# A change to a kernel

A Trainium2 kernel in raw Bass. Each change is traced through the code before it is run; then its result is given, and at the end why.

## The inputs

From the reference program:

~~~python
D_MODEL = 1024
BATCH = 1
SEQ = 512
DEPTH = 1
DEC_BATCH = 8
DEC_SEQ = 8
PAST_LEN = 2048
PAGE_SIZE = 128
M_HEADS = 4
M_HEAD_DIM = 128
M_WIDTH = M_HEADS * M_HEAD_DIM
M_CHUNK = 64
CONV_WIDTH = 4
QK_WIDTH = 2 * M_WIDTH
A_HEADS = 4
A_HEAD_DIM = 128
A_GROUP_WIDTH = A_HEADS * A_HEAD_DIM
WINDOWS = (128, 512, 2048)
DILATIONS = (1, 4, 16)
N_GROUPS = 3
A_OUT_WIDTH = A_GROUP_WIDTH
IN_SPLITS = (QK_WIDTH, M_WIDTH, M_WIDTH, M_HEADS, M_HEADS) + (A_GROUP_WIDTH,) * (3 * N_GROUPS) + (D_MODEL, D_MODEL)
D_IN = sum(IN_SPLITS)
P_HEADS = 8
P_QDIM = 256
P_HALF = P_QDIM // 2
P_NKEYS = 128
P_EXPERTS = P_NKEYS * P_NKEYS
P_TOPK = 16
P_TOKEN_BLOCK = 256
RMS_EPS = 1e-6
kernel_name = 'hybrid_mlstm_dilated_attn_peer_step'
~~~

The reference program's inputs, by name, type and shape:

~~~text
x_prompt: float32 [1, 512, 1024]
x_sample: float32 [8, 8, 1024]
cache_win0_kv: float32 [1, 8, 128, 2, 4, 128]
cache_win1_kv: float32 [1, 8, 512, 2, 4, 128]
cache_win2_kv: float32 [1, 8, 2048, 2, 4, 128]
state_mlstm_C: float32 [1, 8, 4, 128, 128]
state_mlstm_n: float32 [1, 8, 4, 128]
state_mlstm_m: float32 [1, 8, 4]
state_conv: float32 [1, 8, 3, 1024]
c_prompt: float32 [1, 1024]
c_sample: float32 [8, 1024]
w_ada: float32 [1, 1024, 6144]
b_ada: float32 [1, 6144]
g_pre1: float32 [1, 1024]
g_post1: float32 [1, 1024]
g_pre2: float32 [1, 1024]
g_post2: float32 [1, 1024]
w_in: float32 [1, 1024, 8712]
conv_w: float32 [1, 4, 1024]
conv_b: float32 [1, 1024]
b_igate: float32 [1, 4]
b_fgate: float32 [1, 4]
mh_norm_g: float32 [1, 512]
w_a: float32 [1, 512, 1024]
w_b: float32 [1, 512, 1024]
w_out: float32 [1, 1024, 1024]
peer_wq: float32 [1, 1024, 2048]
peer_k1: float32 [1, 128, 128]
peer_k2: float32 [1, 128, 128]
peer_u: float32 [1, 16384, 1024]
peer_v: float32 [1, 16384, 1024]
~~~

## The kernel

This version passes the check below. Parts that the changes do not touch are left out, as marked.

~~~python
from contextlib import ExitStack
import numpy as np
import concourse.bass as bass
from concourse import mybir
F32 = mybir.dt.float32
U32 = mybir.dt.uint32
ALU = mybir.AluOpType
ACT = mybir.ActivationFunctionType
AX = mybir.AxisListType.X
P = 128
D = 1024
KD = D // P
SEQ = 512
PT = SEQ // P
NS, LS = 8, 8
TS = NS * LS
T = SEQ + TS
TH = T // 2
H = 4
G = 3
WINDOWS = (128, 512, 2048)
DILATIONS = (1, 4, 16)
RES = (1, 4, 8)
# ... lines 24 to 27 left out
SLOTS = PH * TOPK
# ... lines 29 to 32 left out
CHUNK = 512
# ... lines 34 to 43 left out
HALF = SEQ // 2
# ... lines 45 to 52 left out
def key_cols(i):
    parity, half = parity_of(i)
    near, own = (2 + half) * P, (1 + half) * P
    return [(0, half * P, near, 0), (1, parity * HALF, own, near), (2, parity * HALF, own, near + own)]
NKMAX = max(sum(n for _, _, n, _ in key_cols(i)) for i in range(PT))
def constants():
# ... lines 59 to 64 left out
    row = np.arange(P)
    smask = np.zeros((P, 2, G * (P + TS)), np.float32)
    for q in range(2):
        own = q * 4 + (row // LS) % 4
        at = row % LS
        for g in range(G):
# ... lines 71 to 73 left out
            new = (own[:, None] == seq[None, :]) & (dist >= 0) & (dist % DILATIONS[g] == 0)
# ... lines 75 to 80 left out
    carry[0:SEQ:P] = 0.0
    carry[SEQ::LS] = 0.0
    restart = np.zeros(T)
    restart[SEQ::LS] = NEG
# ... lines 85 to 104 left out
def placed(nc, name, shape, offset):
    return nc.alloc_sbuf_tensor_at(name, shape, F32, offset=offset)
# ... lines 107 to 119 left out
        self.eng, self.sem, self.n = eng, sem, 0
# ... lines 121 to 124 left out
class FirstInput:
    FIRST = 3
    STAT, ROOT, PIECE, FOLD = 0, 2, 6, 7
    QUARTER = T // 4
    PAIRS = KD // 2
    def __init__(self, nc, k, d, ctx, at_pieces, at_small):
        self.k, self.d = k, d
        sb = lambda n, s: ctx.enter_context(nc.sbuf_tensor(n, s, F32))
        self.w = placed(nc, "ada_w", [P, KD, KD, 2 * P], at_pieces)
        self.part = placed(nc, "ada_part", [P, 2, 2 * P], at_small)
        self.mean = placed(nc, "ada_mean", [P, T], at_small + 2048)
        self.ones = placed(nc, "ada_ones", [P, 32], at_small + 2048 + 4 * T)
        self.pick = placed(nc, "ada_pick", [P, 4, P], at_small + 2048 + 4 * T + 128)
        self.rt, self.rs = (placed(nc, name, [P, self.QUARTER], at_small + 4224 + 4 * T + 4 * self.QUARTER * n)
                            for n, name in enumerate(("ada_rt", "ada_rs")))
# ... lines 140 to 144 left out
        self.ready = [k.sem(f"ada_w_ready{c}") for c in range(KD)]
# ... lines 146 to 153 left out
    def load(self, sp, w):
        d, half = self.d, KD // 2
        sp.dma_start(self.cT[:], d["cT"]).then_inc(self.s_c, 16)
        for n in range(2):
            cs = slice(n * half, (n + 1) * half)
            sp.dma_start(self.k.hT[:, cs, :], d["xT"][:, cs, :]).then_inc(self.s_x[n], 16)
        for c in range(KD):
            sp.dma_start(self.w[:, c], d["w_ada_in"][c]).then_inc(self.ready[c], 16)
            if c % 2:
                sp.dma_start(w[:, c - 1:c + 1, :], d["w_attn_qk"][0][:, c - 1:c + 1, :]).then_inc(self.qk_ready[c // 2], 16)
    def constants(self, act):
        k, d = self.k, self.d
        for dst, src in ((self.fold9, "c_fold9"), (self.bcol, "b_ada"), (self.gcol, "g_pre1")):
            act.dma_start(dst[:], d[src]).then_inc(self.s_const, 16)
        for dst, src in ((k.ident, "c_ident"), (k.sel, "c_sel"), (k.block, "c_block"), (k.fold, "c_fold"), (k.iota, "c_iota")):
            act.dma_start(dst[:], d[src]).then_inc(k.s_const, 16)
# ... lines 170 to 177 left out
    def sums(self, pe):
        Q = self.QUARTER
        pe.wait_ge(self.s_ones, 2)
        for at, (c, done) in enumerate(((0, self.s_sqa), (2, self.s_sqd), (4, self.s_sqa), (6, self.s_sqd))):
            pe.wait_ge(done, at // 2 + 1)
# ... lines 183 to 194 left out
    def piece(self, pe, c):
        pe.wait_ge(self.ready[c], 16)
# ... lines 197 to 225 left out
    def prompt(self, act, c):
# ... lines 227 to 229 left out
        act.activation(k.hT[:, c, 0:SEQ], k.hT[:, c, 0:SEQ], ACT.Identity, scale=k.scale1[:, c, 0:1],
# ... lines 231 to 234 left out
    def modulation(self, dve, c):
        k = self.k
        dve.wait_ge(self.s_fold, c + 1)
        src = self.k.ps[:, self.FOLD, :]
        dve.tensor_scalar(k.shift1[:, c, :], src[:, 0:NC], self.bcol[:, 0, c:c + 1], None, ALU.add)
        dve.tensor_scalar(k.scale1[:, c, :], src[:, NC:2 * NC], self.bcol[:, 1, c:c + 1], self.gcol[:, c:c + 1], ALU.add,
                          ALU.mult).then_inc(self.s_scale, 1)
    def sample(self, dve, chain, c):
        k = self.k
        x = k.hT[:, c, SEQ:T].rearrange("p (s l) -> p s l", s=NS)
# ... lines 245 to 248 left out
class LateModulation:
    CHUNKS = 4 * D // CHUNK
    SLOTS = 1
    BANK = 7
    def __init__(self, nc, k, d, ctx):
        sb = lambda n, s: ctx.enter_context(nc.sbuf_tensor(n, s, F32, side="right"))
        self.k, self.d = k, d
        self.ring = sb("late_ring", [P, self.SLOTS, KD, CHUNK])
        self.bias, self.gain = sb("late_bias", [P, D]), sb("late_gain", [P, D])
        self.rows = sb("late_rows", [P, D])
        self.ready = [k.sem(f"late_w_ready{r}") for r in range(self.SLOTS)]
        self.s_mm, self.s_in, self.s_taken, self.s_rows, self.s_out = (
            k.sem("late_" + n) for n in ("mm", "in", "taken", "rows", "out"))
    def load(self, sp, chunks):
        for w in chunks:
            if w >= self.SLOTS:
                sp.wait_ge(self.s_mm, w - self.SLOTS + 1)
            sp.dma_start(self.ring[:, w % self.SLOTS], self.d["w_ada"][w]).then_inc(
                self.ready[w % self.SLOTS], 16)
# ... lines 268 to 270 left out
    def product(self, pe, w):
        pe.wait_ge(self.ready[w % self.SLOTS], 16 * (w // self.SLOTS + 1))
        if w >= 4:
            pe.wait_ge(self.s_taken, w // 4)
        for c in range(KD):
            for j in range(4):
                mm = pe.matmul(self.k.ps[32 * j:32 * j + 32, self.BANK, (w % 4) * P:(w % 4 + 1) * P], self.k.cs[:, c, :],
                               self.ring[:, w % self.SLOTS, c, j * P:(j + 1) * P], start=c == 0, stop=c == KD - 1)
# ... lines 279 to 287 left out
        if half == 0:
            dve.tensor_tensor(rows[:, o:mid], rows[:, o:mid], gain[:, o:mid], ALU.mult).then_inc(self.s_rows, 1)
        else:
            dve.scalar_tensor_tensor(rows[:, o:mid], rows[:, o:mid], 1.0, gain[:, o:mid], ALU.add,
                                     ALU.mult).then_inc(self.s_rows, 1)
            dve.tensor_tensor(rows[:, mid:], rows[:, mid:], gain[:, mid:], ALU.mult).then_inc(self.s_rows, 1)
    def store(self, sp):
        sp.wait_ge(self.s_rows, 3)
        for j in range(4):
            dst = self.d["rows"].rearrange("n a (w j x) -> n (a w) j x", w=2, j=4)[:, :, j, :]
            sp.dma_start(dst, self.rows[32 * j:32 * j + NC, :].rearrange("n (w x) -> n w x", x=P)).then_inc(self.s_out, 16)
        sp.wait_ge(self.s_out, 64)
        rows = self.d["rows"].rearrange("n j x -> n (j x)")
        sp.dma_start(self.d["rows_of"][0:P], rows[0].partition_broadcast(P)).then_inc(self.s_out, 16)
        for s in range(NS):
            at = P + s * LS
            sp.dma_start(self.d["rows_of"][at:at + LS], rows[1 + s].partition_broadcast(LS)).then_inc(self.s_out, 16)
def weight_ring(nc, k, name, ctx, slots, side=None):
    ring = Shared()
    ring.w = ctx.enter_context(nc.sbuf_tensor(name + "_ring", [P, slots, KD, CHUNK], F32, side=side))
    ring.ready = [k.sem(f"{name}_w_ready{r}") for r in range(slots)]
    ring.slots, ring.loaded = slots, 0
    return ring
def attention_projections(nc, k, d, a, held, late, first):
# ... lines 312 to 318 stand in the diff
            else:
                row = row.rearrange("p (c q) -> p c q", c=2)
                act.activation(row[:, :, 0:TH // 2], by_parity(halves[0]), ACT.Copy)
                act.activation(row[:, :, TH // 2:HALF], by_parity(halves[1][:, 0:SEQ - TH]), ACT.Copy)
            return act.activation(k.qkS[:, H * n + j, :], halves[1][:, SEQ - TH:], ACT.Copy)
        jobs.append(("feature", d["w_attn_qk"][n], take))
    for g in range(G):
        def take(act, j, r, res, g=g):
            return act.activation(a.v[:, j, g, :], res, ACT.Copy)
        jobs.append(("token", d["w_attn_v"][g], take))
    units = []
    for n, (kind, _, _) in enumerate(jobs):
        units += [(n, j) for j in range(CHUNK // P if kind == "feature" else NCH)]
    last_unit = {}
    for u, (n, _) in enumerate(units):
        last_unit[n] = u
    folded = [u for u, (n, j) in enumerate(units) if jobs[n][0] == "token" and j == PT]
    ps, hT = k.ps, k.hT
    def banks(u):
        return (4, 5) if u == 2 else (u % 2, 2 + u % 2)
    wring, ready, slots = held.w, held.ready, held.slots
    s_mm, s_ev, s_half, s_whole = (k.sem(f"ap_{n}") for n in ("mm", "taken", "half", "whole"))
    with nc.Block() as block:
        @block.gpsimd
        def _(pool):
            first.fill(pool)
            for u in range(len(units) - 3):
                pool.wait_ge(s_mm, u + 1)
                for _ in range(1 + u % 2):
                    dst, src = k.rolls.pop()
                    pool.dma_start(dst, src).then_inc(k.s_roll, 16)
        @block.sync
        def _(sp):
            first.load(sp, wring[:, 0])
            for n in range(1, slots):
                sp.dma_start(wring[:, n], jobs[n][1]).then_inc(ready[n], 16)
            a.masks.load(sp)
            late.load(sp, range(1))
            late.load_rows(sp)
            for n in range(slots, len(jobs)):
                sp.wait_ge(s_mm, last_unit[n - slots] + 1)
                late.load(sp, range(n - slots + 1, n - slots + 2))
                sp.dma_start(wring[:, n % slots], jobs[n][1]).then_inc(ready[n % slots], 16)
# ... lines 362 to 368 stand in the diff
                sp.wait_ge(s_ev, last_unit[2 * G + g] + 1)
                sp.dma_start(d["v_p"][g], a.v[:, :, g, :]).then_inc(a.s_kv, 16)
        @block.tensor
        def _(pe):
            def feature(u, j, w, c):
                on = dict(start=c == 0, stop=c == KD - 1)
                left, right = banks(u)
                pe.matmul(ps[:, left, 0:TH], w[:, c, j * P:(j + 1) * P], hT[:, c, 0:TH], **on)
                return pe.matmul(ps[:, right, 0:TH], w[:, c, j * P:(j + 1) * P], hT[:, c, TH:T], **on)
            first.sums(pe)
            pe.wait_ge(first.s_cs, 1)
            pe.wait_ge(first.s_silu, 1)
            first.piece(pe, 0)
            first.spread(pe)
            pe.wait_ge(first.s_const, 48)
            first.folded(pe, 0)
            for c in range(KD):
                if c + 1 < KD:
                    first.piece(pe, c + 1)
                pe.wait_ge(first.qk_ready[c // 2], 16)
                pe.wait_ge(first.s_prompt, c + 1)
                pe.wait_ge(first.s_sample, c + 1)
                for u in range(first.FIRST):
                    mm = feature(u, u, wring[:, 0], c)
# ... lines 393 to 396 left out
            for u in range(first.FIRST, len(units)):
                n, j = units[u]
                if j == 0:
                    pe.wait_ge(ready[n % slots], 16 * (n // slots + (n % slots > 0)))
# ... lines 401 to 422 left out
        def _(dve):
# ... lines 424 to 445 left out
            for f, u in enumerate(folded):
# ... lines 447 to 455 left out
        def _(act):
# ... lines 457 to 474 left out
            for u, (n, j) in enumerate(units):
# ... lines 476 to 488 left out
class Masks:
    def __init__(self, nc, k, d, ctx):
        self.d = d
        self.tile = ctx.enter_context(nc.sbuf_tensor("pa_masks", [P, 2 * NATIVE + 2 * HALF], F32))
        self.loaded = k.sem("pa_masks")
    def load(self, sp):
        sp.dma_start(self.tile[:], self.d["c_masks"]).then_inc(self.loaded, 16)
# ... lines 496 to 498 left out
class MlstmProjections:
    SLOTS = 2
    BANK = 6
    WIDE = CHUNK // 2
    def __init__(self, nc, k, d, m, ctx):
        self.k, self.m = k, m
        self.ring = ctx.enter_context(nc.sbuf_tensor("mp_ring", [P, self.SLOTS, KD, self.WIDE], F32))
        self.ready = [k.sem(f"mp_w_ready{r}") for r in range(self.SLOTS)]
# ... lines 507 to 510 left out
        for load in range(self.loads):
            self.pieces += [(load, j) for j in range(4 if load < 4 else NCH)]
            self.last.append(len(self.pieces))
        self.done_pe = self.done_act = 0
    def load(self, sp, loads):
        for n in loads:
            if n >= self.SLOTS:
                sp.wait_ge(self.s_mm, self.last[n - self.SLOTS])
            sp.dma_start(self.ring[:, n % self.SLOTS], self.weights[n]).then_inc(self.ready[n % self.SLOTS], 16)
    def product(self, pe, count):
        for u in range(self.done_pe, self.done_pe + count):
            n, j = self.pieces[u]
            if j == 0:
                pe.wait_ge(self.ready[n % self.SLOTS], 16 * (n // self.SLOTS + 1))
            if u >= 2:
                pe.wait_ge(self.s_taken, u - 1)
            w, hT, bank = self.ring[:, n % self.SLOTS], self.k.hT, self.BANK + u % 2
# ... lines 528 to 530 left out
                    mm = pe.matmul(self.k.ps[:, bank, 0:TH], w[:, c, j // 2 * P:(j // 2 + 1) * P],
                                   hT[:, c, j % 2 * TH:(j % 2 + 1) * TH], **on)
                else:
                    mm = pe.matmul(self.k.ps[0:tile_rows(j), bank, 0:self.WIDE], hT[:, c, tile_cols(j)], w[:, c, :], **on)
            mm.then_inc(self.s_mm, 1)
        self.done_pe += count
    def take(self, act, count):
        m = self.m
        for u in range(self.done_act, self.done_act + count):
            n, j = self.pieces[u]
            res = self.k.ps[:, self.BANK + u % 2, :]
            act.wait_ge(self.s_mm, u + 1)
            if n < 4:
                b = 2 * n + j // 2
                if j % 2 == 0:
                    ins = act.activation(m.raw[:, b, CW - 1:CW - 1 + TH], res[:, 0:TH], ACT.Copy)
                else:
                    act.activation(m.raw[:, b, CW - 1 + TH:CW - 1 + SEQ], res[:, 0:SEQ - TH], ACT.Copy)
                    out = m.rawS[:, b].rearrange("p (s l) -> p s l", s=NS)[:, :, CW - 1:CW - 1 + LS]
                    ins = act.activation(out, res[:, SEQ - TH:TH].rearrange("p (s l) -> p s l", s=NS), ACT.Copy)
            else:
                r, first = tile_rows(j), n % 2 * H // 2
                ins = act.activation(m.v[0:r, j, first:first + H // 2, 0:P],
                                     res[0:r, 0:self.WIDE].rearrange("p (h n) -> p h n", n=P), ACT.Copy)
# ... lines 555 to 561 stand in the diff
        prob = placed(nc, "pa_prob", [P, 2, NKMAX], k.keep)
        probT = placed(nc, "pa_probT", [P, 2, NKMAX], k.keep + 8 * NKMAX)
        mx = sb("pa_mx", [P, N, 4])
        nb = sb("pa_nb", [P, N])
        den = sb("pa_den", [P, N])
        rden = sb("pa_rden", [P, N])
        s_s, s_max, s_exp, s_norm, s_t, s_te, s_pv, s_o, s_chain = (
            k.sem("pa_" + n) for n in ("scores", "max", "exp", "norm", "turned", "turned_taken", "pv",
                                       "out", "chain"))
        ps = k.ps
        flat = ps[:, 3:6, :].rearrange("p b n -> p (b n)")
        pv = ps[:, 5, CHUNK - P:]
        mp = MlstmProjections(nc, k, d, m, ctx)
        first_pieces = [1] * 10 + [0] * 6
        with nc.Block() as block:
            @block.sync
            def _(sp):
                mp.load(sp, range(mp.SLOTS))
                sp.dma_start(d["v_p"][G - 1], a.v[:, :, G - 1, :]).then_inc(a.s_kv, 16)
# ... lines 581 to 586 stand in the diff
                for s in range(N):
                    pool.wait_ge(s_t, s + 1)
                    for _ in range(min(3 if s % 2 else 2, len(k.rolls))):
                        dst, src = k.rolls.pop()
                        pool.dma_start(dst, src).then_inc(k.s_roll, 16)
            @block.tensor
            def _(pe):
                def scores(s):
                    i, h = steps[s]
                    if s >= 1:
# ... lines 597 to 604 stand in the diff
                    if s + 1 < N:
                        scores(s + 1)
                    mp.product(pe, first_pieces[s])
                    pe.wait_ge(s_norm, s + 1)
                    if s >= 1:
                        pe.wait_ge(s_o, s)
                    nk = sum(n for _, _, n, _ in key_cols(i)) // P
                    for b in range(nk):
                        mm = pe.transpose(flat[:, b * P:(b + 1) * P], prob[:, s % 2, b * P:(b + 1) * P], k.ident[:])
                    mm.then_inc(s_t, 1)
                    mp.product(pe, 1)
                    pe.wait_ge(s_te, s + 1)
                    b = 0
                    for g, first, n, _ in key_cols(i):
                        for t in range(first // P, (first + n) // P):
                            mm = pe.matmul(pv, a.v[:, t, g, h * P:(h + 1) * P],
                                           probT[:, s % 2, b * P:(b + 1) * P], start=b == 0, stop=b == nk - 1)
                            b += 1
                    mm.then_inc(s_pv, 1)
            @block.vector
            def _(dve):
                chain = Chain(dve, s_chain)
                dve.wait_ge(a.masks.loaded, 16)
                for s, (i, h) in enumerate(steps):
                    dve.wait_ge(s_s, s + 1)
# ... lines 630 to 644 left out
            def _(act):
                def turned(s):
                    i, h = steps[s]
# ... lines 648 to 658 left out
                    parity, half = parity_of(i)
                    out = by_parity(k.oaT[:, h, half * HALF:(half + 1) * HALF])[:, parity, :]
                    act.activation(out, pv, ACT.Copy).then_inc(s_o, 1)
                for s, (i, h) in enumerate(steps):
                    nk = sum(n for _, _, n, _ in key_cols(i))
                    act.wait_ge(s_max, s + 1)
                    act.activation(prob[:, s % 2, 0:nk], prob[:, s % 2, 0:nk], ACT.Exp, bias=nb[:, s:s + 1],
                                   scale=SCALE, accum_out=den[:, s:s + 1]).then_inc(s_exp, 1)
                    if s >= 1:
                        turned(s - 1)
                turned(N - 1)
class SampleAttention:
    UNITS = ([(0, 0)] + [(1, r) for r in range(RES[1])], [(2, r) for r in range(4)], [(2, r) for r in range(4, RES[2])])
    PARTS = len(UNITS)
    ALL = sum(UNITS, [])
    NW = len(ALL) * H
    NZ = 2
    SR = 3
    QUADS = 2
    AQ = NS // QUADS
    QT = AQ * LS
    OLD, NEW = G * P, G * TS
    SCORES, NEWS = 5, 7
    TURNED, OUT, SUMS = 5, 7, 3
# ... lines 683 to 689 stand in the diff
        self.pN = sb("sa_pN", [TS, self.QUADS * G, P])
        self.pT = sb("sa_pT", [P, self.QUADS * G, P])
# ... lines 692 to 698 stand in the diff
            k.sem("sa_" + n) for n in ("zero", "mask", "used", "spread", "news", "max", "exp", "norm", "turned", "taken",
                                       "chain", "out"))
        self.jobs = [(v, s, part) for v in range(2) for s in range(NS) for part in range(self.PARTS)]
    def load(self, sp, jobs):
        d, ring = self.d, self.ring
        for n in jobs:
            v, s, part = self.jobs[n]
            slot = self.slot(n)
            if n > self.SR:
                sp.wait_ge(self.s_used, n - self.SR + 1)
            units = self.UNITS[part]
            small, large = ("vcacheA", "vcacheB") if v else ("kcacheA", "kcacheB")
            src = d[small][s] if part == 0 else d[large][s][:, (part - 1) * 4 * H * P:part * 4 * H * P]
            sp.dma_start(ring[:, slot, 0:len(units) * H * P], src).then_inc(self.ready[slot], 16)
    def slot(self, n):
        return (n - 1) % self.SR
    def zero(self, pool):
        end = self.NW * self.QT
        pool.memset(self.spread[:, 0, end:], 0.0).then_inc(self.s_zero, 1)
        pool.memset(self.spread[:, 0, 0:end], 0.0)
        pool.memset(self.spread[:, 1:], 0.0).then_inc(self.s_zero, 1)
    def places(self, n, g):
        QT = self.QT
        o = [u[0] for u in self.ALL].index(g) * H * QT + QT - LS
# ... lines 723 to 731 left out
    def lay(self, dve, n):
# ... lines 733 to 739 left out
        for g in range(G):
            if n < NS:
                src = self.k.qkS[:, 2 * g * H:(2 * g + 1) * H, s * LS:(s + 1) * LS]
            else:
                src = self.pT[:, s // self.AQ * G + g, :].rearrange("p (h n) -> p h n", h=H)[:, :, a * LS:(a + 1) * LS]
            ins = dve.tensor_copy(self.places(n, g), src.rearrange("p h (j r) -> p r h j", r=RES[g]))
# ... lines 746 to 766 left out
    def product_part(self, pe, n, part):
        ps, QT = self.k.ps, self.QT
        v, s = divmod(n, NS)
        q = s // self.AQ
        job, units = n * self.PARTS + part, self.UNITS[part]
        if part == 0:
            pe.wait_ge(self.s_spread, n + 1)
        if job == 0:
            pe.wait_ge(self.k.s_ahead, 16)
            keys = self.ahead
        else:
            slot = self.slot(job)
            self.arrived[slot] += 16
            pe.wait_ge(self.ready[slot], self.arrived[slot])
            keys = self.ring[:, slot, :]
        w = H * sum(len(u) for u in self.UNITS[:part])
        for u, (g, r) in enumerate(units):
            last = s % self.AQ == self.AQ - 1 and r == RES[g] - 1 and (v == 0 or g == G - 1)
            for h in range(H):
# ... lines 786 to 788 left out
                mm = pe.matmul(o, self.spread[:, n % self.NZ, at:at + QT], keys[:, (u * H + h) * P:(u * H + h + 1) * P],
# ... lines 790 to 793 left out
        smask, ps, sc, OLD, NEW = self.smask, self.k.ps, self.sc, self.OLD, self.NEW
# ... lines 795 to 823 left out
        ps, pN = self.k.ps, self.pN
# ... lines 825 to 849 left out
    def take_out(self, act):
        k, QT = self.k, self.QT
        act.wait_ge(self.s_turned, 2)
        for q in range(self.QUADS):
            ins = act.activation(k.oaT[:, :, SEQ + q * QT:SEQ + (q + 1) * QT],
# ... lines 855 to 866 left out
CG_LOADS = NS * SampleAttention.PARTS
def conv_and_gates(nc, k, d, m, sa):
    RAWS = NS * (CW - 1 + LS)
    with ExitStack() as ctx:
        sb = lambda n, s, dt=F32: ctx.enter_context(nc.sbuf_tensor(n, s, dt))
# ... lines 872 to 880 left out
        ig, fg, lf, e, bb = (placed(nc, "cg_" + n, [H, T], k.keep + 4 * T * j)
                             for j, n in enumerate(("ig", "fg", "lf", "e", "b")))
        mt = carry
        WIDE = CHUNK // 2
        ow = placed(nc, "cg_ow", [P, KD, WIDE], k.keep + 4 * T * 5)
        s_wg, ow_ready, s_om, s_ot = k.sem("cg_wg_ready"), k.sem("cg_ow_ready"), k.sem("cg_o_mm"), k.sem("cg_o_taken")
        mprev = sb("cg_mprev", [H, PT + NS])
        mlast = sb("cg_mlast", [H, PT + NS])
        s_in, s_st, s_gm, s_gt, s_lf, s_f, s_cv, s_silu, s_rows, s_exp, s_tr, s_chain, s_out, s_new, s_mn, s_sc = (
            k.sem("cg_" + n) for n in ("in", "state", "gate_mm", "gate_taken", "logf", "f_abs", "conv", "silu", "rows",
                                       "exp", "turned", "chain", "out", "new", "mnew", "kscale"))
        s_one, s_zero = k.sem("cg_act"), k.sem("cg_rows_zero")
        ps = k.ps
        FIRST_HALVES = (2, 2, 1, 1, 1, 1, 1, 1)
        SECOND = len(FIRST_HALVES)
        HEADS_ORDER = tuple(range(H, 2 * H)) + tuple(range(H))
        def row_of(kind):
            return m.rows[32 * kind:32 * kind + H]
        def rows(t):
            return t[:, 0:SEQ].rearrange("h (c t) -> h c t", c=PT), t[:, SEQ:T].rearrange("h (s l) -> h s l", s=NS)
        with nc.Block() as block:
            @block.sync
            def _(sp):
                sp.dma_start(wg[:], d["w_gates"]).then_inc(s_wg, 16)
# ... lines 905 to 911 stand in the diff
                sp.wait_ge(s_om, NCH)
                sp.dma_start(ow[:], d["w_mlstm"][7]).then_inc(ow_ready, 16)
                for dst, src in ((m.tri[:], "c_tri"), (m.stri[:], "c_stri"), (m.mhg[:], "mh_norm_g")):
                    sp.dma_start(dst, d[src]).then_inc(m.s_const, 16)
                sa.load(sp, range(SECOND + sa.SR, CG_LOADS - sa.PARTS))
                sp.wait_ge(s_mn, 2)
                sp.dma_start(d["m_new"], m.new[:]).then_inc(m.s_new, 16)
                sp.wait_ge(s_new, 2)
                sp.dma_start(d["conv_p"], newp[:]).then_inc(s_out, 16)
                sp.dma_start(d["conv_s"], news[:]).then_inc(s_out, 16)
                sp.dma_start(sa.smask[:].rearrange("p q n -> p (q n)"), d["c_smask"]).then_inc(sa.s_mask, 16)
                sa.load(sp, range(CG_LOADS - sa.PARTS, CG_LOADS))
                sp.wait_ge(s_out, 32)
            @block.gpsimd
            def _(pool):
                sa.zero(pool)
                pool.memset(m.rows, 0.0).then_inc(s_zero, 1)
                pool.memset(m.v[:, :, :, P:WITH], 1.0)
                for at, b in enumerate(HEADS_ORDER[0:H]):
                    pool.wait_ge(s_silu, at + 1)
                    pool.tensor_scalar(m.qk[:, b, :], m.qk[:, b, :], SCALE, None, ALU.mult).then_inc(s_sc, 1)
                pool.wait_ge(s_sc, H)
            @block.tensor
            def _(pe):
# ... lines 936 to 959 left out
                for step in range(KD):
                    for j, (gate, half) in enumerate(GATES):
# ... lines 962 to 976 left out
            def _(act):
# ... lines 978 to 997 left out
                def silu(at):
                    b = HEADS_ORDER[at]
                    act.wait_ge(s_cv, at + 1)
                    act.activation(m.qk[:, b, :], m.qk[:, b, :], ACT.Silu).then_inc(s_silu, 1)
# ... lines 1002 to 1022 left out
            def _(dve):
# ... lines 1024 to 1027 left out
                def conv_states():
# ... lines 1029 to 1034 left out
                    dve.tensor_copy(newp[:], m.raw[:, :, SEQ:SEQ + CW - 1]).then_inc(s_new, 1)
# ... lines 1036 to 1038 left out
                def convolution(b):
                    raw = m.raw[:, b, :]
                    rs = m.rawS[:, b].rearrange("p (s l) -> p s l", s=NS)
                    op, os_ = m.qk[:, b, 0:SEQ], m.qk[:, b, SEQ:T].rearrange("p (s l) -> p s l", s=NS)
                    dve.tensor_scalar(op, raw[:, 0:SEQ], cw[:, b, 0:1], cw[:, b, CW:CW + 1], ALU.mult, ALU.add)
                    chain.step(dve.tensor_scalar(os_, rs[:, :, 0:LS], cw[:, b, 0:1], cw[:, b, CW:CW + 1],
                                                 ALU.mult, ALU.add))
                    for j in range(1, CW):
                        dve.scalar_tensor_tensor(op, raw[:, j:j + SEQ], cw[:, b, j:j + 1], op, ALU.mult, ALU.add)
# ... lines 1048 to 1052 left out
                def gate_rows():
# ... lines 1054 to 1058 left out
                    first = lambda t: t[:, SEQ:T].rearrange("h (s l) -> h s l", s=NS)[:, :, 0]
# ... lines 1060 to 1108 left out
class Merge:
    UNITS = 2 * KD
    ORDER = tuple(range(1, 2 * KD, 2)) + tuple(range(0, 2 * KD, 2))
    GATE, BRANCH = 5, 6
    def __init__(self, nc, k, d, o, ctx):
        self.k, self.d, self.o = k, d, o
        self.sig = ctx.enter_context(nc.sbuf_tensor("mg_sig", [P, 2, 2 * P], F32))
        self.s_gate, self.s_branch, self.s_sig, self.s_taken, self.s_add = (
            k.sem("mg_" + n) for n in ("gate", "branch", "sigmoid", "taken", "add"))
    def load(self, sp, t):
        if t >= 2:
            sp.wait_ge(self.s_branch, t - 1)
        sp.dma_start(self.o.unit[:, t % 2], self.d["w_merge"][self.ORDER[t]]).then_inc(self.o.unit_ready[t % 2], 16)
    def product(self, pe, t):
# ... lines 1123 to 1132 left out
        src = k.oaT if self.ORDER[t] % 2 else k.hmT
        for c in range(H):
            mm = pe.matmul(k.ps[:, self.BRANCH, cols], unit[:, KD + c, :], src[:, c, 0:P], start=c == 0, stop=c == H - 1)
# ... lines 1136 to 1159 left out
def mlstm_and_merge(nc, k, d, m, sa, o):
# ... lines 1161 to 1164 left out
    with ExitStack() as ctx:
        sb = lambda n, s, dt=F32: ctx.enter_context(nc.sbuf_tensor(n, s, dt))
# ... lines 1167 to 1179 left out
        qm = placed(nc, "ml_qm", [P, H, NS * (TS + LS)], m.at_rows)
        vm = placed(nc, "ml_vm", [TS, H, NS, P], m.at_qk)
        mg = Merge(nc, k, d, o, ctx)
        s_out = o.s_states
        s_in, s_pre, s_e, s_w, s_s, s_mid, s_iw, s_h1, s_ms, s_rt, s_hn, s_tr, s_tt, s_c, s_vm, s_su, s_sc, s_dec, s_z, s_qm, s_chain = (
# ... lines 1185 to 1187 left out
        ps = k.ps
# ... lines 1189 to 1197 left out
        with nc.Block() as block:
            @block.sync
            def _(sp):
                sp.dma_start(C0[:], d["C0"]).then_inc(s_in, 16)
                def cache(n, parts=range(sa.PARTS)):
                    sa.load(sp, [n * sa.PARTS + part for part in parts])
                mg.load(sp, 0)
                mg.load(sp, 1)
                cache(NS)
                cache(NS + 1)
                for t in AFTER_SUMS[0]:
                    mg.load(sp, t + 2)
                for c in range(1, NCH):
                    if c < LAST:
                        cache(NS + 2 * c, (0,))
                    for t in BEFORE_SUMS[c]:
                        mg.load(sp, t + 2)
# ... lines 1215 to 1217 left out
                    for t in AFTER_SUMS[c]:
                        if t + 2 < mg.UNITS:
                            mg.load(sp, t + 2)
# ... lines 1221 to 1235 left out
            def _(pool):
# ... lines 1237 to 1239 left out
                for h in range(H):
                    out = qm[:, h, :].rearrange("p (s r) -> p s r", r=TS + LS)[:, :, 0:LS]
                    ins = pool.tensor_copy(out, m.qk[:, h, SEQ:T].rearrange("p (s l) -> p s l", s=NS))
# ... lines 1243 to 1256 left out
            def _(pe):
                def scores(c):
# ... lines 1259 to 1263 left out
                    for h in range(H):
                        o = h * P
                        pe.transpose(ps[0:r, 0, o:o + P], m.qk[:, H + h, cols], k.ident[:])
                        pe.matmul(ps[0:r, 1, o:o + r], k.sel[:, o:o + r], m.M[:, cols], start=True, stop=True)
                        mm = pe.matmul(ps[0:r, 2, o:o + r], m.qk[:, H + h, cols], m.qk[:, h, cols],
                                       start=True, stop=True)
                    mm.then_inc(s_pre, 1)
                def sums(c):
                    r, cols = tile_rows(c), tile_cols(c)
                    pe.wait_ge(s_s, c + 1)
# ... lines 1274 to 1278 left out
                    for h in range(H):
                        vh = m.v[0:r, c, h, 0:WITH]
                        pe.matmul(summed(INTRA, h, r), sT[0:r, h, 0:r], vh, start=True, stop=True)
                        if c < LAST:
                            pe.matmul(summed(INTER, h, r), m.qk[:, h, cols], C[:, h, 0:WITH], start=True, stop=True)
# ... lines 1284 to 1383 left out
            def _(dve):
# ... lines 1385 to 1388 left out
                for c in range(NCH):
# ... lines 1390 to 1398 left out
                    dve.tensor_tensor(sT[0:r, :, 0:r], w[0:r, :, 0:r], by_head(2, r)[:, :, 0:r],
                                      ALU.mult).then_inc(s_s, 1)
# ... lines 1401 to 1463 left out
REST = T - GROUPED
# ... lines 1465 to 1469 left out
FINAL = {i: b for b, (i, _) in enumerate(BLOCKS)}
OPENING = {i: b for b, (i, _) in reversed(list(enumerate(BLOCKS)))}
QUERY_BANK, SCORE_BANK, SUM_BANK, SIDE_BANK = 0, 1, 2, 6
# ... lines 1473 to 1477 left out
PIECES = [(r, h, half, span) for r, (h, spans) in enumerate(ROUNDS) for span in spans for half in range(2)]
ROUND_START = [[r for r, *_ in PIECES].index(at) for at in range(len(ROUNDS))] + [len(PIECES)]
def pieces_for(i, h):
    tile = tile_cols(i)
    return 1 + max(n for n, (_, head, _, span) in enumerate(PIECES)
# ... lines 1483 to 1496 left out
PIECE_AT = {piece_place(n): n for n in range(FIRST_LOOPED, len(PIECES))}
# ... lines 1498 to 1542 left out
WIDE = RING + 3
# ... lines 1544 to 1549 left out
for _n, _s in enumerate(SLOT):
# ... lines 1551 to 1558 left out
def output_and_experts(nc, k, d, e, front):
    with ExitStack() as ctx:
        sb = lambda n, s, dt=F32: ctx.enter_context(nc.sbuf_tensor(n, s, dt))
        ring, gate2, fy = e.ring, e.gf[:, 0:2], e.gf[:, 2]
# ... lines 1563 to 1574 left out
        cand = placed(nc, "pr_cand", [P, TOPK, TOPK], k.at_sel)
        crest = placed(nc, "pr_crest", [P, TOPK, TOPK], k.at_sel + 4 * TOPK * TOPK)
# ... lines 1577 to 1601 left out
        s_keys, s_in, s_q, s_qt, s_sc, s_sct, s_nt, s_ex, s_idx, s_dot, s_gel, s_dg, s_v, s_cf, s_fsq, s_fms, s_frt, s_ft, s_y, s_out, s_chain, s_act = (
            k.sem("pr_" + n) for n in ("keys", "in", "query", "query_taken", "scores", "scores_taken", "top", "exp",
# ... lines 1604 to 1611 left out
        ps = k.ps
        rest_cols = slice(GROUPED, T)
        rows_of = d["rows_of"].rearrange("t (j x) -> t j x", x=D)
        def row(n):
            s = slot(n)
            return ring[:, s, :] if s < RING else e.joined if s == RING else e.wide[:, s - RING - 1, :]
# ... lines 1618 to 1627 left out
        def unit_tile(v):
            if v in RING_HOME:
                return ring[:, RING_HOME[v], 0:(KD + H) * P].rearrange("p (c n) -> p c n", n=P)
            return front.unit[:, side_home(v)[0]]
        with nc.Block() as block:
            @block.sync
            def _(sp):
# ... lines 1635 to 1662 left out
                for g in range(PER * FINAL[PT]):
                    done = PIECE_AT.get(g, -1) + 1
                    if done in ROUND_START[3:-1]:
                        sp.wait_ge(s_q, done)
                        load_query_weights(sp, d, e, ROUND_START.index(done))
# ... lines 1668 to 1686 left out
                    if tile and tile[1] == 0:
                        i = tile[0]
                        sp.wait_ge(s_mm, i + 1)
                        src = d["x_prompt"][i * P:(i + 1) * P] if i < PT else d["x_sample"]
                        sp.dma_start(e.x1(i)[0:tile_rows(i)], src).then_inc(front.s_xr[i - GROUP], 16)
# ... lines 1692 to 1705 left out
            def _(pool):
                for b in range(len(BLOCKS)):
                    pool.wait_ge(s_picked, b + 1)
                    for j in range(TOPK):
# ... lines 1710 to 1720 left out
                        pool.indirect_dma_start(row(n), None, d["uv"],
# ... lines 1722 to 1724 left out
            def _(pe):
# ... lines 1726 to 1768 left out
                def unit1(v):
# ... lines 1770 to 1784 left out
                    src = k.oaT if u % 2 else k.hmT
                    for c in range(H):
                        mm = pe.matmul(ps[:, branches, cols], tile[:, KD + c, :], src[:, c, TILE1], start=c == 0, stop=c == H - 1)
# ... lines 1788 to 1796 left out
                def rest_branch(u):
                    if u >= 1:
                        pe.wait_ge(s_taken, u)
                    src = k.oaT if u % 2 else k.hmT
                    for c in range(H):
                        mm = pe.matmul(ps[:, SIDE_BANK + 1, 0:REST], front.unit[:, u % 2, KD + c, :], src[:, c, rest_cols],
# ... lines 1803 to 1844 left out
                for b, (i, h) in enumerate(BLOCKS):
# ... lines 1846 to 1848 left out
                    for q in range(PER):
                        for j in range(q * BATCH, (q + 1) * BATCH):
                            n = b * TOPK + j
                            pe.wait_ge(s_dg, n + 1)
                            for t, tokens in enumerate(sum_rows(i)):
                                for half in range(2):
                                    o = D + half * CHUNK
                                    mm = pe.matmul(ps[half * TS:(half + 1) * TS, bank + t, :], diag[tokens, slot(n), :],
                                                   row(n)[tokens, o:o + CHUNK], start=b == OPENING[i] and j == 0,
# ... lines 1858 to 1885 left out
            def _(act):
# ... lines 1887 to 1959 left out
                def turned(i):
                    r, bank = tile_rows(i), 4 if i < GROUP else SIDE_BANK
                    act.wait_ge(s_tr, i + 1)
                    src = ps[:, bank:bank + 2, :].rearrange("p b (c t) -> p (b c) t", t=P)
                    act.activation(e.h2T[:, :, tile_cols(i)], src[:, :, 0:r], ACT.Copy).then_inc(s_tt, 1)
# ... lines 1965 to 1971 left out
                def rest_copied(f):
                    act.wait_ge(s_out_mm, f + 1)
                    src, n = ps[:, SIDE_BANK + f % 2, :], REST - TS
                    act.activation(e.x1b[:, 0:PT - GROUP, f * P:(f + 1) * P], src[:, 0:n].rearrange("p (t n) -> p t n", n=P), ACT.Copy)
                    act.activation(e.x1(PT)[:, f * TS:(f + 1) * TS], src[:, n:REST], ACT.Copy).then_inc(s_yT, 1)
# ... lines 1977 to 1993 left out
                for b, (i, h) in enumerate(BLOCKS):
# ... lines 1995 to 2041 left out
            def _(dve):
# ... lines 2043 to 2082 left out
                def dots_of(b, q):
                    for j in range(BATCH):
                        n = b * TOPK + q * BATCH + j
                        dve.wait_ge(arrived[slot(n)], 16 * ARRIVALS[n])
                        u = row(n)[:, 0:D]
# ... lines 2088 to 2200 left out
def build(nc, d):
    with ExitStack() as ctx:
        sb = lambda n, s, dt=F32, c=ctx: c.enter_context(nc.sbuf_tensor(n, s, dt))
# ... lines 2204 to 2207 left out
            return k.early[-1]
        k.s_roll = ctx.enter_context(nc.semaphore("rolled"))
        k.sem = early_sem
        k.ps = ctx.enter_context(nc.psum_tensor("ps", [P, 8, 512], F32))
        k.ident = sb("ident", [P, P])
        k.at_sel = aligned(nc.sbuf_base)
        k.sel = sb("sel", [H, H * P])
        k.block = sb("block", [TS, NS])
        k.fold = sb("fold", [P, TS])
        k.iota = sb("iota", [P, TOPK])
        k.shift1 = sb("shift1", [P, KD, NC])
        k.scale1 = sb("scale1", [P, KD, NC])
        k.rolls = roll_pieces(d)
        k.n_rolls = len(k.rolls)
        trunk = sb("trunk", [P, 2 * KD, T])
        k.hT, k.oaT, k.hmT = trunk[:, 0:KD, :], trunk[:, KD:KD + H, :], trunk[:, KD + H:, :]
        ml, raws = ExitStack(), ExitStack()
        with ExitStack() as att, ExitStack() as beside:
            k.cs = sb("silu_c", [P, KD, 32], F32, att)
            held = weight_ring(nc, k, "ap", beside, NR, "right")
            k.s_const = k.sem("constants")
            k.square = trunk[:, KD:, :]
            k.qkS = sb("qkS", [P, 2 * G * H, TS], F32, att)
            k.vS = sb("vS", [TS, G, H * P], F32, att)
# ... lines 2232 to 2238 stand in the diff
                a.s_kv = k.sem("pa_kv")
                late = LateModulation(nc, k, d, beside)
                a.s_rows_out = late.s_out
                with ExitStack() as start:
                    first = FirstInput(nc, k, d, start, at_qk, at_qk + 4 * KD * KD * 2 * P)
                    attention_projections(nc, k, d, a, held, late, first)
                beside.close()
                o = Shared()
                o.unit = ctx.enter_context(nc.sbuf_tensor("side_unit", [P, 2, KD + H, P], F32, side="right"))
                o.merged = ctx.enter_context(nc.sbuf_tensor("merged", [P, GROUP, KD, P], F32, side="right"))
                k.keep = nc.sbuf_top
                ms = lambda n, s: ml.enter_context(nc.sbuf_tensor(n, s, F32, side="right"))
                m = Shared()
                m.v, m.o = ms("m_v", [P, NCH, H, STEP]), ms("m_o", [P, NCH, H * P])
                rs = lambda n, s: raws.enter_context(nc.sbuf_tensor(n, s, F32, side="right"))
# ... lines 2254 to 2259 stand in the diff
            k.sem = lambda n: ctx.enter_context(nc.semaphore(n))
            at_ring = aligned(nc.sbuf_base)
            sa = SampleAttention(nc, k, d, att, m.keys)
            o.w = placed(nc, "op_w", [P, 2, KD, CHUNK], at_ring)
            o.s_states = k.sem("state_out")
            o.s_w = [k.sem(f"op_w{n}") for n in range(2)]
            o.unit_ready = [k.sem(f"side_unit_ready{u}") for u in range(2)]
            ls = lambda n, s: att.enter_context(nc.sbuf_tensor(n, s, F32))
            m.at_qk = aligned(nc.sbuf_base)
            m.qk = ls("m_qk", [P, 2 * H, T])
            m.at_rows = aligned(nc.sbuf_base)
            m.rows = ls("m_rows", [P, 4, T])[:, 0, :]
            m.M, m.decay = ls("m_M", [H, T]), ls("m_decay", [H, PT + NS])
            m.cols, m.dcols = ls("m_cols", [P, NCH, 4, H]), ls("m_dcols", [P, H, PT + NS])
            m.tri, m.stri, m.mhg = ls("m_tri", [P, P]), ls("m_stri", [P, TS]), ls("m_mhg", [P, H])
            m.new = ls("m_new", [H, 1 + NS])
            m.s_const, m.s_new, m.s_o = k.sem("m_const"), k.sem("m_new_out"), k.sem("m_output_gate")
            conv_and_gates(nc, k, d, m, sa)
            raws.close()
            mlstm_and_merge(nc, k, d, m, sa, o)
            ml.close()
        e = Shared()
        e.x1a, first_h2, e.keysT = sb("x1_first", [P, GROUP, D]), sb("h2_first", [P, D]), sb("pr_keysT", [P, 2, NKEYS])
# ... lines 2283 to 2285 left out
        e.ring = sb("pr_ring", [P, RING, 2 * D])
# ... lines 2287 to 2292 left out
        e.first = trunk[:, 0:4, 0:GROUPED]
# ... lines 2294 to 2304 left out
def kernel(**inputs):
# ... lines 2306 to 2320 left out
    ins = {
# ... lines 2322 to 2335 left out
        "w_merge": np.stack([np.concatenate([by_row(part(14 + br)[:, o:o + P]), by_row(a[name][0][:, o:o + P])], 1)
                             for o in range(0, D, P) for br, name in enumerate(("w_a", "w_b"))]),
# ... lines 2338 to 2351 left out
    for g in range(G):
        c = a[f"cache_win{g}_kv"][0]
        ins[f"cache{g}"] = c.reshape(NS, -1)
        keys = c[:, :, 0].reshape(NS, P, DILATIONS[g], H, P)[:, :, :RES[g]]
        kc.append(keys.transpose(0, 4, 2, 3, 1).reshape(NS, P, -1))
        vc.append(c[:, :, 1].reshape(NS, P, DILATIONS[g], H * P)[:, :, :RES[g]].reshape(NS, P, -1))
    ins["kcacheA"] = np.concatenate(kc[:2], 2)
    ins["kcacheB"] = kc[2]
# ... lines 2360 to 2363 left out
    outs = {
        "y_p": (SEQ, D), "y_s": (TS, D), "kT_p": (G, P, H, SEQ), "v_p": (G, P, PT, W), "kT_s": (G, P, H, TS),
# ... lines 2366 to 2379 left out
    for g in range(G):
        keys, vals = r["kT_p"][g], r["v_p"][g].transpose(1, 0, 2)
        if g:
            keys = keys.reshape(P, H, 2, HALF).transpose(0, 1, 3, 2).reshape(P, H, SEQ)
            vals = vals.reshape(2, 2, P, W).transpose(1, 2, 0, 3)
        keys, vals = keys.transpose(2, 1, 0), vals.reshape(SEQ, H, P)
        keep = min(WINDOWS[g], SEQ)
        win_p.append(np.stack([keys, vals], 1)[SEQ - keep:][None, None])
# ... lines 2388 to 2397 left out
~~~

## The check

Each version is built for the chip and then run in the instruction-level simulator with its race detector on. The run must end, and the outputs must be finite and agree with the reference within bounds. A version can fail by a data race, a semaphore race, a deadlock, NaN or inf, wrong values, a read of memory that it has not written, or a refusal by the build. The simulator fills memory that was never written with NaN and refuses most reads of bytes that still belong to an earlier tile. The race detector takes semaphore waits and drains, with what follows from them, as order. Queue order serves between TensorE's matmuls and transposes, except in the row-tile case below; on another engine it does not order a compute instruction's write after an earlier compute instruction's read, whatever the distance. It also counts as data races, when nothing orders them, two engines on one PSUM bank and 32-partition quadrant, reads included; two matmuls from different row tiles of one tiling mode into one bank and quadrant; and two Pool instructions in which different Q7 cores both read or both write the same 16 partitions, the cores being counted from each operand's start partition. A wait on an engine's compute instruction covers its earlier compute instructions. Most reads of SBUF or PSUM bytes last written under another tensor's name are refused, padding included.

## Change 1, to the kernel above

~~~diff
--- before.py
+++ after.py
@@ -312,7 +312,7 @@
     jobs = []
     for n in range(2 * G):
         def take(act, j, halves, n=n):
-            row = a.qk[:, H * n + j, :]
+            row = a.qk[:, j, n, :]
             if n == 1:
                 act.activation(row[:, 0:TH], halves[0], ACT.Copy)
                 act.activation(row[:, TH:SEQ], halves[1][:, 0:SEQ - TH], ACT.Copy)
@@ -362,7 +362,7 @@
                 done = n - slots
                 if done < 2 * G and done % 2:
                     sp.wait_ge(s_ev, last_unit[done] + 1)
-                    sp.dma_start(d["kT_p"][done // 2], a.qk[:, done * H:(done + 1) * H, :]).then_inc(a.s_kv, 16)
+                    sp.dma_start(d["kT_p"][done // 2], a.qk[:, :, done, :]).then_inc(a.s_kv, 16)
             late.load(sp, range(len(jobs) - slots + 1, late.CHUNKS))
             late.store(sp)
             for g in range(G - 1):
@@ -555,7 +555,7 @@
             ins.then_inc(self.s_taken, 1)
         self.done_act += count
 def prompt_attention(nc, k, d, a, m):
-    steps = [(i, h) for i in range(PT) for h in range(H)]
+    steps = [(i, h) for h in range(H) for i in range(PT)]
     N = len(steps)
     with ExitStack() as ctx:
         sb = lambda n, s, dt=F32: ctx.enter_context(nc.sbuf_tensor(n, s, dt))
@@ -581,6 +581,10 @@
                 mp.load(sp, range(mp.SLOTS, mp.loads))
                 sp.dma_start(m.keys, d["kcacheA"][0]).then_inc(k.s_ahead, 16)
                 sp.wait_ge(a.s_kv, 16 * 2 * G)
+                for h, (src, n) in enumerate(((d["kcacheB"][0][:, 0:4 * H * P], 4), (d["kcacheB"][0][:, 4 * H * P:], 4),
+                                              (d["kcacheA"][1], 5))):
+                    sp.wait_ge(s_s, PT * (h + 1))
+                    sp.dma_start(k.keys[:, h, 0:n * H * P], src).then_inc(k.s_first[h], 16)
                 sp.wait_ge(a.s_rows_out, 16 * (4 + 1 + NS))
             @block.gpsimd
             def _(pool):
@@ -597,8 +601,8 @@
                         pe.wait_ge(s_max, s)
                     for g, first, n, _ in key_cols(i):
                         own = parity_tile(i) * P
-                        mm = pe.matmul(ps[:, g, 0:n], a.qk[:, 2 * g * H + h, own:own + P],
-                                       a.qk[:, (2 * g + 1) * H + h, first:first + n], start=True, stop=True)
+                        mm = pe.matmul(ps[:, g, 0:n], a.qk[:, h, 2 * g, own:own + P],
+                                       a.qk[:, h, 2 * g + 1, first:first + n], start=True, stop=True)
                     mm.then_inc(s_s, 1)
                 scores(0)
                 for s, (i, h) in enumerate(steps):
@@ -683,7 +687,8 @@
     def __init__(self, nc, k, d, ctx, ahead):
         self.k, self.d, self.ahead = k, d, ahead
         sb = lambda n, s: ctx.enter_context(nc.sbuf_tensor(n, s, F32))
-        self.ring = sb("sa_ring", [P, self.SR, len(self.UNITS[0]) * H * P])
+        sb("sa_ring", [P, self.SR, len(self.UNITS[0]) * H * P])
+        self.ring = k.keys
         self.spread = sb("sa_spread", [P, self.NZ, (self.NW + 1) * self.QT])
         self.sc = sb("sa_sc", [P, self.QUADS, self.OLD + self.NEW])
         at_mask = aligned(nc.sbuf_base)
@@ -692,7 +697,7 @@
         self.smask = placed(nc, "sa_smask", [P, self.QUADS, self.OLD + self.NEW], at_mask)
         self.oN = self.sc[:, 0, 0:self.QUADS * P].rearrange("p (q n) -> p q n", q=self.QUADS)
         self.mx, self.nb, self.den, self.rden = (sb("sa_" + n, [P, self.QUADS]) for n in ("mx", "nb", "den", "rden"))
-        self.ready = [k.sem(f"sa_ready{r}") for r in range(self.SR)]
+        self.ready = k.s_first
         self.arrived = [0] * self.SR
         (self.s_zero, self.s_mask, self.s_used, self.s_spread, self.s_news, self.s_nb, self.s_exp, self.s_norm, self.s_turned,
          self.s_taken, self.s_chain, self.s_out) = (
@@ -905,7 +910,6 @@
                 sp.dma_start(ow[:], d["w_mlstm"][6]).then_inc(ow_ready, 16)
                 for dst, src in ((gb[:], "b_gates"), (m0[:], "m0"), (carry[:], "c_carry"), (restart[:], "c_restart")):
                     sp.dma_start(dst, d[src]).then_inc(s_in, 16)
-                sa.load(sp, range(1, 1 + sa.SR))
                 for dst, src in ((state[:], "stateT"), (cw[:], "conv_w")):
                     sp.dma_start(dst, d[src]).then_inc(s_st, 16)
                 sa.load(sp, range(1 + sa.SR, SECOND + sa.SR))
@@ -2232,7 +2236,8 @@
             with ExitStack() as pa:
                 a = Shared()
                 at_qk = aligned(nc.sbuf_base)
-                a.qk = sb("a_qk", [P, 2 * G * H, SEQ], F32, pa)
+                k.keys = placed(nc, "sa_keys", [P, SampleAttention.SR, len(SampleAttention.UNITS[0]) * H * P], at_qk)
+                a.qk = sb("a_qk", [P, H, 2 * G, SEQ], F32, pa)
                 at_v = aligned(nc.sbuf_base)
                 a.v = sb("a_v", [P, PT, G, H * P], F32, pa)
                 a.masks = Masks(nc, k, d, pa)
@@ -2254,6 +2259,7 @@
                 m.raw, m.rawS = rs("m_raw", [P, 2 * H, CW - 1 + SEQ]), rs("m_rawS", [P, 2 * H, NS * (CW - 1 + LS)])
                 m.keys = m.o[:].rearrange("p t n -> p (t n)")
                 k.s_ahead = ctx.enter_context(nc.semaphore("sa_ahead"))
+                k.s_first = [ctx.enter_context(nc.semaphore(f"sa_ready{r}")) for r in range(SampleAttention.SR)]
                 prompt_attention(nc, k, d, a, m)
             nc.clear_and_free_semaphores(k.early)
             nc.all_engine_barrier()
~~~

### Trace

1. The diff, hunk by hunk.
   - `take`: row becomes `a.qk[:, j, n, :]`.
   - The `kT_p` store reads `a.qk[:, :, done, :]`.
   - `steps` becomes head-major, with N = 16.
   - Sync queue of `prompt_attention`: three loads into `k.keys`, gated by `s_s`, incrementing `k.s_first[h]`.
   - `scores`: operands become `a.qk[:, h, 2g, ...]` and `a.qk[:, h, 2g+1, ...]`, into PSUM banks 0 to 2.
   - `SampleAttention`: "sa_ring" is allocated but unnamed, and `self.ring = k.keys`.
   - `self.ready = k.s_first`.
   - `conv_and_gates`: `sa.load(sp, range(1, 1 + sa.SR))` is removed.
   - `build`: `k.keys` is placed at `at_qk`, and `a.qk` has shape [P, H, 2G, SEQ].
   - `build`: three semaphores `sa_ready{r}` come from `ctx`.

2. Layout of `a.qk`. Formerly index `H*n + j` held job n, head j. Now it is `[j, n]`. The score reads were `2*g*H + h` (n = 2g) and `(2*g+1)*H + h` (n = 2g+1), and are now `[h, 2g]` and `[h, 2g+1]`. For g=2, h=3 these are [3,4] and [3,5], inside 4 by 6. The row is still [P, 512], so the parity rearrangement and the `row[:, TH:SEQ]` slices still fit. The store gives [P, 4, 512] against `kT_p[g]` of (P, H, SEQ), head by head. Dim 0 still carries the partitions. The values agree.

3. Does the new row order let ScalarE overwrite `ada_w` too early? `ada_w` covers 8*8*256*4 = 65536 bytes from `at_qk`, and all 49152 bytes of `a.qk` lie under it in either layout. PE issues `first.piece(pe, c + 1)` up to piece 7 at c = 6, before the c = 7 matmuls that finish units 0 to 2. The Trainium skill's TensorE page says matmuls complete in program order, so a finished unit 0 implies that every piece has been read. This holds wherever the row lies. The waits in `take`'s caller are in left-out lines that are indexed by u and unchanged. Closed.

4. Bytes of `k.keys`. One slot is 5*4*128*4 = 10240 bytes, since `UNITS[0]` has 1 + 4 entries. The slots are [0,10240), [10240,20480) and [20480,30720). One head of `a.qk` is 6*512*4 = 12288 bytes, so the heads are [0,12288), [12288,24576), [24576,36864) and [36864,49152). Slot 0 touches head 0; slot 1 touches heads 0 and 1; slot 2 touches heads 1 and 2. Head 3 is never touched.

5. Are those heads dead when the loads start? The gate is `sp.wait_ge(s_s, PT * (h + 1))`: 4, 8, 12. With `steps = [(i, h) for h in range(H) for i in range(PT)]`, steps 0 to 3 are head 0, 4 to 7 head 1, 8 to 11 head 2. `mm.then_inc(s_s, 1)` is on the last matmul of each step, and earlier matmuls have finished by then. Value 4 ends head 0, 8 ends head 1, 12 ends head 2. Slot 1 needs 8 and slot 2 needs 12, so both match. Under the old tile-major order the same counts would have been wrong, so the reordering supports the gates.

6. The other readers of `a.qk` are the `kT_p` DMAs. The wait `sp.wait_ge(a.s_kv, 16 * 2 * G)` = 96 precedes the three loads. The increments are three `kT_p` stores, two `v_p` stores in the projections and `v_p[G - 1]` here: six times 16 = 96. Only the full total meets it, so all of them have landed. ScalarE's writes to `a.qk` precede the score matmuls that `s_s` covers. No unordered access remains.

7. Can the sync queue stall? Before the new waits come `mp.load(2..)`, whose waits are on `mp`'s own counts, fed by PE at one or two pieces per step. Scores need no DMA issued after these waits. PE's `mp.product` needs only loads placed ahead of them. `s_s` reaches 16, above 12. No cycle.

8. Does the new order break the ping-pong in `prompt_attention`? Key counts now vary between neighbouring steps: half 0 gives 256+128+128 = 512 (4 blocks), half 1 gives 384+256+256 = 896 (7 blocks).
   - Transposes fill flat blocks 0 to 6, banks 3 and 4. `pv` is in bank 5, columns 384 to 511.
   - `scores(s)` waits `s_max >= s`, so step s-1 has been consumed whatever its width.
   - Transposes of step s follow PE's earlier `pe.wait_ge(s_te, s)` from step s-1, as well as `s_o >= s`.
   - Step s writes `prob[:, s % 2]` after `s_s >= s + 1`. `scores(s)` stands in PE's queue behind the transposes of s-2, so those reads are over.
   - `probT` has the reader `pv` of s-2, and `turned(s-2)` copied that output earlier on ScalarE; its exact wait is in left-out lines.

   A wider step after a narrower one reads only its own nk columns, which it wrote itself. The output address in `oaT` is taken from (i, h), so the order does not move it. The vector lines are partly left out; `mx`, `nb` and `den` are by step.

9. Content of the three loads. `slot(n) = (n - 1) % 3`: job 1 (sample 0, part 1) slot 0, job 2 (part 2) slot 1, job 3 (sample 1, part 0) slot 2. The sources are `kcacheB[0]` columns 0:2048 and 2048:4096 (8 residues * 512 = 4096) and `kcacheA[1]` with 5*512 = 2560. They equal what `load` would have issued. The destination widths 4, 4, 5 times 512 match.

10. Semaphore counts after the removed load. `conv_and_gates` continues at `range(4, 11)`. For n = 4, `n > self.SR` waits `s_used >= 2`, which is jobs 0 and 1 used. PE's `arrived[0]` goes 16 for job 1, then 32 for job 4, and the second increment is issued only after job 1 was used. The early clear covers `k.early`, and `k.s_first` comes from `nc.semaphore` in `ctx`, so a late DMA increment is not lost or raced. The DMA skill page says that only the full 16 means landed, and two DMAs in flight sharing a semaphore would spoil that. Here each slot has its own, with one load in flight.

11. Does anything overwrite `k.keys` before it is read? `at_qk` is the aligned base on entering `pa`. When `pa` closes, the left base returns there, as the later buffers in between (`o.unit`, `merged`, `m.*`) have `side="right"`. `at_ring` and the unnamed "sa_ring" therefore start at the same point with 30720 bytes, exactly the size of `k.keys`, and `sa_spread` lies behind. Nobody writes under the name "sa_ring", and reader and writer both use `k.keys`, so name ownership agrees. `o.w` at `at_ring` is the old overlay with the same range. `placed` does not raise the allocator's base: `pa_prob` is placed at `k.keep` and small `sb` tensors still follow it. `a.qk` keeps its size, so space is unchanged.

12. Weighing. The riskiest new access is the load of slot 2 into bytes of heads 1 and 2 while attention still runs. It is closed by `sp.wait_ge(s_s, PT * (h + 1))` = 12 together with the head-major `steps`, and by the `a.s_kv` wait for the stores. The remaining doubt is in left-out vector and scalar lines that might depend on the order of steps. The forecast is a pass.

Verdict before the run: it passes the check (chance of passing: 86 in 100).

### Result

The version passed the check. It also gave the right result on a Trainium2 chip.

## Why change 1 passed

A near version read memory that it had not written, or went out of bounds:

~~~text
RuntimeError: Attempt to read data for sbuf tensor sa_ring (id: 52) accessed memory that's potentially conflicting with
  - pa_early_keys_1555 (line 106, 
~~~

From that version to this one:

~~~diff
--- before.py
+++ after.py
@@ -562,5 +562,4 @@
         prob = placed(nc, "pa_prob", [P, 2, NKMAX], k.keep)
         probT = placed(nc, "pa_probT", [P, 2, NKMAX], k.keep + 8 * NKMAX)
-        early_keys = placed(nc, "pa_early_keys", [P, SampleAttention.SR, len(SampleAttention.UNITS[0]) * H * P], a.at_qk)
         mx = sb("pa_mx", [P, N, 4])
         nb = sb("pa_nb", [P, N])
@@ -586,5 +585,5 @@
                                               (d["kcacheA"][1], 5))):
                     sp.wait_ge(s_s, PT * (h + 1))
-                    sp.dma_start(early_keys[:, h, 0:n * H * P], src).then_inc(k.s_first[h], 16)
+                    sp.dma_start(k.keys[:, h, 0:n * H * P], src).then_inc(k.s_first[h], 16)
                 sp.wait_ge(a.s_rows_out, 16 * (4 + 1 + NS))
             @block.gpsimd
@@ -689,5 +688,6 @@
         self.k, self.d, self.ahead = k, d, ahead
         sb = lambda n, s: ctx.enter_context(nc.sbuf_tensor(n, s, F32))
-        self.ring = sb("sa_ring", [P, self.SR, len(self.UNITS[0]) * H * P])
+        sb("sa_ring", [P, self.SR, len(self.UNITS[0]) * H * P])
+        self.ring = k.keys
         self.spread = sb("sa_spread", [P, self.NZ, (self.NW + 1) * self.QT])
         self.sc = sb("sa_sc", [P, self.QUADS, self.OLD + self.NEW])
@@ -2237,5 +2237,5 @@
                 a = Shared()
                 at_qk = aligned(nc.sbuf_base)
-                a.at_qk = at_qk
+                k.keys = placed(nc, "sa_keys", [P, SampleAttention.SR, len(SampleAttention.UNITS[0]) * H * P], at_qk)
                 a.qk = sb("a_qk", [P, H, 2 * G, SEQ], F32, pa)
                 at_v = aligned(nc.sbuf_base)
~~~

The easiest place to break was ownership of bytes loaded in one phase and read in a later one. The sync queue of `prompt_attention` writes three slots, and the PE of `SampleAttention` reads them through `keys = self.ring[:, slot, :]`.

The near version wrote them as `pa_early_keys` and read them as `sa_ring`. Its message names exactly that pair: a read for `sa_ring` over bytes still held by `pa_early_keys`. The rule, from the stated check, is that most reads of SBUF or PSUM bytes last written under another tensor's name are refused. Here `self.ring = k.keys` makes writer and reader one tensor, `sa_keys`, placed at `at_qk`. The bare `sb("sa_ring", ...)` call still reserves 3*5*4*128*4 = 30720 bytes, so that `sa_spread` stays behind them.

The overlay on live `a.qk` is kept right by `sp.wait_ge(s_s, PT * (h + 1))` with head-major `steps`. Slot 1, bytes 10240 to 20480, needs heads 0 and 1 finished (8 steps). Slot 2, bytes 20480 to 30720, needs heads 1 and 2 (12 steps). The `kT_p` reads are over after `sp.wait_ge(a.s_kv, 16 * 2 * G)`, that is 96 from six stores.

The trace in hindsight. The forecast was right. Step 11 decided it, since it compared the name of writer and reader; steps 4 to 6 closed the overlay on `a.qk`.

Step 11 is false in "the old overlay with the same range": `o.w` is 2*8*512*4 = 32768 bytes against 30720 for `k.keys`. Nothing in the argument turns on it, as that overlay is not altered.

Steps 3 and 8 rested partly on left-out ScalarE and vector lines. The pass settles for this version that these lines tolerate the head-major order, and that the placement of `k.keys` collides with nothing. The chip result is separate evidence of right values.

To carry over. When loads for a later phase are moved ahead into bytes of a live buffer, check that the later reader uses the same tensor name as the early writer, and that each slot's wait covers every head whose bytes it overlaps.
